# A change to a kernel

A Trainium2 kernel in Tile. Each change is traced through the code before it is run; then its result is given, and at the end why.

## The inputs

From the reference program:

~~~python
D_MODEL = 1024
BATCH = 1
SEQ = 256
DEPTH = 2
N_META = 16
CHUNK = 128
PAD = CHUNK
ROPE_THETA = 10000.0
EPS = 1e-6
LB_FLOOR = 1e-30
RET_HEADS = 4
RET_DK = 128
RET_DV = 256
HG_HEADS = 8
HG_DK = 128
HG_DV = 128
DA_HEADS = 8
DA_DH = 64
DA_DV = 2 * DA_DH
N_BRANCH = 3
BRANCH_WIDTH = 1024
D_FF = 2816
CONV_W = 3
Q_BLOCK = 128
MASK_VALUE = -1e30
RET_QK_W = RET_HEADS * RET_DK
RET_V_W = RET_HEADS * RET_DV
HG_K_W = HG_HEADS * HG_DK
HG_V_W = HG_HEADS * HG_DV
DA_QK_W = DA_HEADS * 2 * DA_DH
DA_V_W = DA_HEADS * DA_DV
IN_SPLITS = (RET_QK_W, RET_QK_W, RET_V_W, RET_V_W, HG_K_W, HG_K_W, HG_V_W, HG_V_W, DA_QK_W, DA_QK_W, DA_V_W, N_BRANCH * D_MODEL)
IN_WIDTH = sum(IN_SPLITS)
F32 = jnp.float32
kernel_name = 'hybrid_retention_hgrn2_diffattn_block'
_drawn_inputs = setup_inputs
def setup_inputs(seed: int = 0) -> dict:
    key = jax.random.key(seed)
    ks = jax.random.split(key, 16)
    def nrm(k, shape, scale):
        return jax.random.normal(k, shape, F32) * scale
    return {
        'x': nrm(ks[0], (BATCH, SEQ, D_MODEL), 1.0),
        'meta': nrm(ks[1], (N_META, D_MODEL), 1.0),
        'norm_mix_g': 1.0 + nrm(ks[2], (DEPTH, D_MODEL), 0.02),
        'w_in': nrm(ks[3], (DEPTH, D_MODEL, IN_WIDTH), D_MODEL ** -0.5),
        'w_branch': nrm(ks[4], (DEPTH, N_BRANCH, BRANCH_WIDTH, D_MODEL), BRANCH_WIDTH ** -0.5),
        'w_out': nrm(ks[5], (DEPTH, D_MODEL, D_MODEL), D_MODEL ** -0.5),
        'hg_lb': nrm(ks[6], (DEPTH, HG_K_W), 0.1),
        'da_lambda': nrm(ks[7], (DEPTH, 4, DA_DH), 0.1),
        'da_subln_g': 1.0 + nrm(ks[8], (DEPTH, DA_DV), 0.02),
        'norm_ffn_g': 1.0 + nrm(ks[9], (DEPTH, D_MODEL), 0.02),
        'w_ffn_in': nrm(ks[10], (DEPTH, D_MODEL, 2 * D_FF), D_MODEL ** -0.5),
        'ffn_conv_w': nrm(ks[11], (DEPTH, CONV_W, 2 * D_FF), CONV_W ** -0.5),
        'ffn_conv_b': nrm(ks[12], (DEPTH, 2 * D_FF), 0.01),
        'w_ffn_out': nrm(ks[13], (DEPTH, D_FF, D_MODEL), D_FF ** -0.5),
        'norm_final_g': 1.0 + nrm(ks[14], (D_MODEL,), 0.02),
    }
def setup_inputs(seed=0):
    import zlib
    import numpy as np
    out = dict(_drawn_inputs(seed))
    spreads = {}
    factors = {'da_subln_g': 4.753,
     'norm_ffn_g': 2.723,
     'ffn_conv_b': 5.683,
     'norm_final_g': 8.311,
     'hg_lb': 8.0}
    for name, (base, spread) in spreads.items():
        noise = np.random.default_rng([zlib.crc32(name.encode()), seed]).standard_normal(out[name].shape)
        drawn = base * np.exp(spread * noise) if base else spread * noise
        out[name] = __import__('jax').numpy.asarray(drawn.astype(out[name].dtype))
    for name, factor in factors.items():
        out[name] = (out[name] * factor).astype(out[name].dtype)
    return out
~~~

## The kernel

This version passes the check below. Parts that the changes do not touch are left out, as marked.

~~~python
import bisect
import heapq
import math
from contextlib import ExitStack
import numpy as np
import concourse.bass as bass
import concourse.tile as tile
from concourse import mybir
from concourse.bass_isa import ReduceOp
F32 = mybir.dt.float32
F32R = mybir.dt.float32r
U8 = mybir.dt.uint8
AF = mybir.ActivationFunctionType
ALU = mybir.AluOpType
PSUM = bass.MemoryType.PSUM
ADD, SUB, MUL = ALU.add, ALU.subtract, ALU.mult
P = 128
DEPTH = 2
META = 16
SEQ = 256
T = META + SEQ
D = 1024
KD = D // P
FF = 2816
FK = FF // P
EPS = 1e-6
THETA = 10000.0
RET_HEADS, RET_DK = 4, 128
DA_DH = 64
MASKED = -1e30
LEVELS = (64, 32, 16, 8, 4, 2, 1)
TAIL = T - 2 * P
BANK = 512
CHUNK_TILES = 8
SLOTS = 14
LEAD = 6.0
MARGIN = 12.0
EARLY = 12.0
DEFER = 4
WARM = 11
MARKS = "+!*"
LATE = 3
HOLD, PULL = 3.0, 8.0
BACK = 0.09
SURE = 0.3
BASE = {"rq": 0, "rk": 4, "rv": 8, "rg": 16, "hq": 24, "hf": 32, "hi": 40, "hg": 48,
        "dq": 56, "dk": 64, "dv": 72, "m0": 80, "m1": 88, "m2": 96}
def _pairs(name, lo, hi):
    return [(name, j) for j in range(lo, hi)]
ORDER = (
    _pairs("hq", 0, 2) + _pairs("hf", 0, 4) + _pairs("hg", 0, 4) + _pairs("hi", 0, 2)
    + [("+hga", 0), ("!hga", 0), ("+hgoa", 0)]
    + _pairs("hq", 2, 4)
    + [("+hgb", 0)]
    + _pairs("rg", 0, 4) + _pairs("rq", 0, 2) + _pairs("rk", 0, 2) + _pairs("hi", 2, 4)
    + _pairs("rv", 0, 4)
    + [("!hgoa", 0), ("+ret", 0)]
    + _pairs("dq", 0, 2) + _pairs("m0", 0, 4)
    + [("!hgb", 0)]
    + _pairs("dv", 0, 2)
    + [("+hgob", 0)]
    + _pairs("dk", 0, 2)
    + [("+daa", 0), ("*b0", 0), ("!ret", 0), ("!hgob", 0)]
    + _pairs("dq", 2, 4) + _pairs("b0", 0, 4) + _pairs("dk", 2, 4) + _pairs("dv", 2, 4)
    + [("+dab", 0)]
    + _pairs("m1", 0, 4)
    + [("*b1", 0)]
    + _pairs("b1", 0, 4)
    + [("*b2", 0), ("!da", 0)]
    + _pairs("m2", 0, 4) + _pairs("b2", 0, 4) + _pairs("wo", 0, 4) + _pairs("fi", 0, 22)
    + _pairs("fo", 0, 4)
)
def _ktiles(name):
    return FK if name == "fo" else KD
def _ks(name):
    ks = list(range(_ktiles(name)))
    if name in BASE or name == "fi":
        return ks
    blocks = [ks[i : i + 4][::-1] for i in range(0, len(ks), 4)]
    if name == "wo":
        blocks[-1] = [5, 4, 7, 6]
    return sum(blocks, [])
def _turns(li):
# ... lines 84 to 87 left out
    if li == 0:
        groups[:2] = [pairs[:2]]
    turned = [[x] for n in (BASE, ("fi",)) for x in [x for x in pairs if x[0] in n][DEFER - 1 : DEFER]]
    out = []
    for group in groups:
        if group == [("fo", 3)]:
            out.append([("fo", 3, k, f) for f in range(2) for k in _ks("fo")])
        else:
# ... lines 96 to 98 left out
            out[-1] += [x + (k, f) for x in group for k in ks[nk // 2 :] for f in range(2)]
            if group in turned:
                out[-1] = out[-1][nk:] + out[-1][:nk]
    if li == DEPTH - 1:
        out.append([("fo", j, k, f) for k in range(FK) for j in range(KD // 2) for f in range(2)])
    return out
STREAM = sum(2 * _ktiles(n) for n, _ in ORDER if n[0] not in MARKS)
LINE = 256
BEGIN = 64
BLOCK = 64
WIDE = 320
ROOM = CHUNK_TILES * P + LINE // 4
T0 = META - 2
FULL = ("rk", "rv", "hf", "hi", "dk", "dv")
APART = (64, 160)
def _places(depth=DEPTH):
# ... lines 115 to 127 left out
    for c in range(0, len(wants), CHUNK_TILES):
        mine = wants[c : c + CHUNK_TILES]
        order, places = list(range(CHUNK_TILES)), [[0] * CHUNK_TILES for _ in range(2)]
        if c // CHUNK_TILES > 1 and None not in mine:
            order.sort(key=lambda i: mine[i][0] % LINE)
        for part in range(2):
            at = 0
# ... lines 135 to 142 left out
def _boxes(*places):
    def box(first, n):
        for inner in (n, 2, 1):
# ... lines 146 to 148 left out
            for at in places:
                at = at[first : first + n]
                one = at[1] - at[0] if inner > 1 else P
                two = at[inner] - at[0] if inner < n else 0
                if one < 1 or two < 0 or any(at[i] != at[0] + i // inner * two + i % inner * one for i in range(n)):
                    break
                dims.append((at[0], two, one))
            if len(dims) == len(places):
                return first, n // inner, inner, dims
# ... lines 158 to 164 left out
def _rope_perm(d):
    out = []
    for q in range(d // 32):
        out += list(range(16 * q, 16 * q + 16))
        out += list(range(d // 2 + 16 * q, d // 2 + 16 * q + 16))
    return np.array(out)
def _columns(name, tile_):
    c = np.arange(tile_ * P, (tile_ + 1) * P)
    if name in ("rq", "rk"):
        return c[_rope_perm(128)]
    if name in ("dq", "dk"):
        p = _rope_perm(64)
        return c[np.concatenate([p, 64 + p])]
    return c
# ... lines 179 to 199 left out
def _rope_tables(d, reps):
    f = np.float32
    inv = f(THETA) ** (-np.arange(0, d, 2, dtype=f) / f(d))
    ang = np.arange(T, dtype=f)[None, :] * inv[:, None].astype(f)
    cos, sin = np.cos(ang).astype(f), np.sin(ang).astype(f)
    perm = _rope_perm(d)
    c = np.concatenate([cos, cos])[perm]
    s = np.concatenate([-sin, sin])[perm]
    return np.tile(c, (reps, 1)), np.tile(s, (reps, 1))
C_COS_R, C_SIN_R, C_COS_D, C_SIN_D, C_MASK, C_IDENT, C_OWN, C_DECT, C_FIRST, C_SUM, C_MAP, C_END = \
    np.cumsum([0, T, T, T, T, T, P, P, P, 4 * META, 4 * META, 2]).tolist()
def _constants():
# ... lines 212 to 219 left out
    def decay(keys, queries):
        gap = (queries[None, :] - keys[:, None]).astype(f)
        d = np.exp(lg[None, :, None] * np.maximum(gap, 0)[:, None, :]) * f(RET_DK ** -0.5)
        return np.where(gap[:, None, :] >= 0, d, 0).astype(f)
# ... lines 224 to 234 left out
    def level(s, keys, queries):
        q, key = np.arange(queries)[None, :], np.arange(keys)[:, None]
        return ((key // (2 * s) == q // s) & (key % (2 * s) < s)).astype(f)
    def odd(keys, queries):
        return (np.arange(keys)[:, None] == 2 * np.arange(queries)[None, :] + 1).astype(f)
    def even(keys, queries):
        return (np.arange(keys)[:, None] == np.arange(queries)[None, :] // 2 * 2).astype(f)
    lev = np.zeros((P, 2 * 64 + 192), f)
    block = [level(s, 32, 16) for s in LEVELS[2:6]] + [odd(32, 16), even(32, 32)]
    lev[:, :112] = np.tile(np.concatenate(block, axis=1), (4, 1))
# ... lines 245 to 247 left out
S_GM, S_GF, S_LB, S_SUB, S_CW, S_CB, S_LAM, S_END = np.cumsum(
    [0, DEPTH * KD, DEPTH * KD, DEPTH * 8, DEPTH, DEPTH * 3 * 2 * FK, DEPTH * 2 * FK,
     DEPTH * 4 * DA_DH]).tolist()
def _small(norm_mix_g, norm_ffn_g, hg_lb, da_subln_g, ffn_conv_w, ffn_conv_b,
           da_lambda):
    def feat(a):
        a = a.reshape(-1, a.shape[-1] // P, P)
        return a.transpose(2, 0, 1).reshape(P, -1)
    parts = [feat(norm_mix_g), feat(norm_ffn_g), feat(hg_lb), feat(da_subln_g),
             feat(ffn_conv_w), feat(ffn_conv_b),
             np.broadcast_to(da_lambda.reshape(1, -1), (P, da_lambda.size))]
    return np.ascontiguousarray(np.concatenate(parts, axis=1))
def _layout(x, meta, norm_mix_g, w_in, w_branch, w_out, hg_lb, da_lambda, da_subln_g,
            norm_ffn_g, w_ffn_in, ffn_conv_w, ffn_conv_b, w_ffn_out, norm_final_g):
    h = np.concatenate([meta, x[0]], axis=0).T.reshape(KD, P, T).transpose(1, 0, 2)
    c, dec, lev = _constants()
    return {
        "h": np.ascontiguousarray(h).reshape(P, KD * T),
        "w": _stream(w_in, w_branch, w_out, w_ffn_in, w_ffn_out),
        "small": _small(norm_mix_g, norm_ffn_g, hg_lb, da_subln_g, ffn_conv_w,
                        ffn_conv_b, da_lambda),
        "const": c, "dec": dec, "lev": lev,
        "gl": np.ascontiguousarray(np.broadcast_to(norm_final_g.reshape(1, D), (P, D))),
    }
class _Op:
    __slots__ = ("engine", "run", "cost", "key", "func", "tiles", "need", "after", "ready", "fed")
    def __init__(self, engine, run, cost, key, func):
        self.engine, self.run, self.cost, self.key, self.func = engine, run, cost, key, func
        self.tiles, self.need, self.after, self.ready, self.fed = set(), 0, [], 0.0, 0.0
class _Plan:
    CROSS = 0.4
    FREE = 0.5
    SWITCH = 1.3
    SETS = {AF.Exp: "le", AF.Ln: "le", AF.Silu: "silu", AF.Sigmoid: "sigmoid"}
    def __init__(self, tc):
        self.tc, self.nc = tc, tc.nc
        self.ops, self.seen, self.tag, self.room = [], {}, {}, {}
        self.key = 0.0
        self.group = None
        self.psum = set()
        self.main = []
    def tile(self, pool, shape, dtype, tag, bufs, name):
        t = pool.tile(shape, dtype, tag=tag, name=name, bufs=bufs)
        n = t.tensor.name
        self.seen[n] = []
        if tag in ("main", "bank", "acc"):
            self.psum.add(n)
        self.tag[n] = tag
        self.room[tag] = bufs
        return t
    def _span(self, ap):
        step = ap.ap[0][0]
        lo = ap.offset % step
        hi = lo + 1 + sum((n - 1) * abs(s) for s, n in ap.ap[1:])
        if ap.tensor.name in self.psum:
            lo, hi = lo // BANK * BANK, -(-hi // BANK) * BANK
        return ap.tensor.name, lo, hi
    def add(self, engine, run, cost, outs, ins, func=None):
        op = _Op(engine, run, cost, self.key, func)
        deps = set()
        for aps, write in ((ins, False), (outs, True)):
            for ap in aps:
                n, lo, hi = self._span(ap)
# ... lines 311 to 330 left out
    def hold(self, *tiles):
        for t in tiles:
            self.ops[-1].tiles.add(t.tensor.name)
    def queue(self, first, last):
        first.need += 1
        last.after.append(first)
    def in_turn(self, ops):
        taken, last = {}, {}
        for op in ops:
            for n in sorted(op.tiles):
                tag = self.tag[n]
                if n in taken:
                    self.queue(op, taken[n])
                    continue
                taken[n] = op
                if last.get(tag, op) is not op:
                    self.queue(op, last[tag])
                last[tag] = op
    def spread(self, ops, a, b):
        total = sum(o.cost + 0.25 for o in ops)
        at = 0.0
        for o in ops:
            o.key = a + (b - a) * at / total
            at += o.cost + 0.25
# ... lines 355 to 372 left out
        def push(op):
            nonlocal count
            count += 1
            heapq.heappush(later[op.engine], (op.ready, count, op))
# ... lines 377 to 379 left out
        def start(op, t):
            want = {}
            for n in op.tiles:
                if n not in held:
                    want[self.tag[n]] = want.get(self.tag[n], 0) + 1
            for tag, k in want.items():
                if len(free[tag]) < k:
                    return None
                t = max(t, sorted(free[tag])[k - 1])
            return t
        def rank(op, t):
            if op.engine == "pe" and op not in mains:
                return op.key - PULL if beside and op.fed + SURE <= t else op.key + HOLD
            late = 8.0 if op.func in self.SETS and self.SETS[op.func] != tables else 0.0
            return op.key + late
# ... lines 395 to 456 left out
    def issue(self):
        order = [None] + self.order()
        with self.tc.manual_schedule():
            for op in order:
                if op is None:
                    self.nc.scalar.preload_act_table_set("natural_log_exp_and_others")
                else:
                    op.run()
class _Engine:
    def __init__(self, plan, engine, name, fixed, each):
        self.plan, self.engine, self.name, self.fixed, self.each = plan, engine, name, fixed, each
    def __getattr__(self, method):
        f = getattr(self.engine, method)
        def call(*args, **kw):
# ... lines 471 to 491 left out
            elif method == "dma_start":
                cost = self.fixed + self.each * n * outs[0].shape[0]
            self.plan.add(self.name, lambda: f(*args, **kw), cost, outs, ins, args[2] if method == "activation" else None)
        return call
class _Weights:
    def __init__(self, plan, pool, w, act, dve, sp):
        self.plan, self.pool, self.w = plan, pool, w
        self.act, self.dve, self.sp = act, dve, sp
        self.used = 0
        self.places = _places()
    def part(self, t, at, two, one, outer, inner):
        return bass.AP(t.tensor, t.offset + at, [list(t.ap[0]), [max(two, 1), outer], [one, inner], [1, P]])
    def next(self):
        c, i = divmod(self.used, CHUNK_TILES)
        self.used += 1
        if i == 0:
            due = self.plan.key
            room = [P, ROOM]
            raw = self.plan.tile(self.pool, [P, CHUNK_TILES * P], F32, "wraw", 3, f"wraw{c}")
            hi = self.plan.tile(self.pool, room, F32R, "whi", 4, f"whi{c}")
            lo = self.plan.tile(self.pool, room, F32R, "wlo", 4, f"wlo{c}")
            self.plan.key = due - LEAD
            pieces = 1 if c > 1 else 2
            for p in range(pieces):
# ... lines 516 to 520 left out
                for first, outer, inner, dims in _boxes(*mine):
                    src = self.part(raw, (p * n + first) * P, inner * P, P, outer, inner)
                    to_hi, to_lo = (self.part(t, *x, outer, inner) for t, x in zip((hi, lo), dims))
                    self.act.activation(to_hi, src, AF.Copy)
                    self.dve.tensor_tensor(out=to_lo, in0=src, in1=to_hi.bitcast(F32), op=SUB)
            self.plan.key = due
            self.cut = hi, lo
        return tuple(t[:, at[i] : at[i] + P] for t, at in zip(self.cut, self.places[c][1]))
    def chunk(self):
        for _ in range(CHUNK_TILES):
            self.next()
        return self.cut
def build(tc, a, depth=DEPTH, probe=None):
    with ExitStack() as ctx:
        plan = _Plan(tc)
        _trace(ctx, tc, plan, a, depth, probe or {})
        plan.issue()
    return plan
def _trace(ctx, tc, plan, a, depth, probe):
# ... lines 540 to 543 left out
    pool = _Engine(plan, nc.gpsimd, "pool", 0.04, 0.85e-3)
    sync = _Engine(plan, nc.sync, "sp", 0.06, 4 / 360e3)
    act_queue = _Engine(plan, nc.scalar, "act", 0.06, 0.0)
    cp = ctx.enter_context(tc.tile_pool(name="cp", bufs=1))
    wp = ctx.enter_context(tc.tile_pool(name="wp", bufs=3))
    sp = ctx.enter_context(tc.tile_pool(name="sp", bufs=SLOTS))
    gp = ctx.enter_context(tc.tile_pool(name="gp", bufs=3))
    tp = ctx.enter_context(tc.tile_pool(name="tp", bufs=2))
    mp = ctx.enter_context(tc.tile_pool(name="mp", bufs=2, space=PSUM))
    bp = ctx.enter_context(tc.tile_pool(name="bp", bufs=2, space=PSUM))
    weights = _Weights(plan, wp, a["w"], act, dve, sync)
    serial = [0]
    def new(pool_, shape, dt, tag, bufs, name):
        serial[0] += 1
        return plan.tile(pool_, shape, dt, tag, bufs, f"{name}_{serial[0]}")
    def fixed(shape, name, dt=F32):
        return new(cp, shape, dt, name, 1, name)
    def slot(name, dt=F32):
        return new(sp, [P, 4 * T], dt, "slot", SLOTS, name)
    def slot4(name, dt=F32):
        return slot(name, dt).rearrange("p (a t) -> p a t", a=4)
    def gate_tile(name):
        return new(gp, [P, KD, T], F32, "gate", 3, name)
    def temp(cols, tag, bufs=2):
        return new(tp, [P, cols], F32, tag, bufs, tag)
    def temp2(tag, bufs=2):
        return temp(2 * T, tag, bufs).rearrange("p (a t) -> p a t", a=2)
    def bank(name):
        return new(bp, [P, 512], F32, "bank", 2, name)
    def acc_bank(name):
        return new(bp, [P, 512], F32, "acc", 2, name)
    def tt(out, x, y, op):
        dve.tensor_tensor(out=out, in0=x, in1=y, op=op)
    def stt(out, x, s, y, op0, op1):
        dve.scalar_tensor_tensor(out=out, in0=x, scalar=s, in1=y, op0=op0, op1=op1)
    def ts(out, x, s1, s2, op0, op1=ALU.bypass):
        dve.tensor_scalar(out=out, in0=x, scalar1=s1, scalar2=s2, op0=op0, op1=op1)
    def pair(t, n=2):
        return t.unsqueeze(1).to_broadcast([t.shape[0], n, t.shape[1]])
    def note(name, t):
        if name in probe:
            sync.dma_start(probe[name], t)
    small = fixed([P, S_END], "small")
    fixed([P, KD], "pad")
    plan.key = -10.0
    sync.dma_start(small[:, :S_LB], a["small"][:, :S_LB])
    h = fixed([P, KD, T], "h")
    for k in range(0, KD, 2):
        plan.key = -9.0 if k == 0 else 1.4 * k - 7.0
        sync.dma_start(h[:, k : k + 2, :].rearrange("p a t -> p (a t)"), a["h"][:, k * T : (k + 2) * T])
    plan.key = 7.0 + EARLY
    sync.dma_start(small[:, S_LB:], a["small"][:, S_LB:])
    plan.key = 12.0 + EARLY
    const = fixed([P, C_END], "const")
    sync.dma_start(const, a["const"])
    ident = const[:, C_IDENT : C_IDENT + P]
    masks = fixed([P, 5 * 64], "masks", U8)
    lev = masks[:, : 2 * 64]
    inner = masks[:64, 2 * 64 :]
    lev_f = slot("levf")[:, : 5 * 64]
    sync.dma_start(lev_f, a["lev"])
    plan.key = 18.0 + EARLY
    dve.tensor_copy(masks, lev_f)
    plan.key = -5.0
    def ones(value, name):
        t = fixed([P, P], name)
        pool.memset(t, value)
        return t
    ones_d = ones(1.0 / D, "ones_d")
    plan.key = -9.5
    warm = bank("warm")
    for _ in range(WARM):
        pe.matmul(warm[:, :P], ones_d, ones_d, start=True, stop=True)
    plan.key = -5.0
    eps = fixed([P, 1], "eps")
# ... lines 619 to 622 left out
    def x_tile(k, folded):
        return tuple(t[:, k % 4, :] for t in xs[1 if k >= 4 else 2 if folded else 0])
# ... lines 625 to 627 left out
    def lambda_init(li):
        return 0.8 - 0.6 * math.exp(-0.3 * li)
    def parameters():
# ... lines 631 to 643 left out
        ts(floor, lbp, 1e-30, None, ALU.max)
        lp = small[:, S_LAM:S_END].rearrange("p (m two d) -> p m two d", two=2, d=DA_DH)
        pr = temp(2 * T, "two_c", 1)[:, : 2 * DEPTH * DA_DH].rearrange("p (m d) -> p m d", d=DA_DH)
        sl = temp(8, "p8")[:, : 2 * DEPTH]
        tt(pr, lp[:, :, 0, :], lp[:, :, 1, :], MUL)
        dve.tensor_reduce(out=sl, in_=pr, axis=mybir.AxisListType.X, op=ADD)
        act.activation(sl, sl, AF.Exp)
        for li in range(DEPTH):
# ... lines 652 to 656 left out
    def rsqrt(out, ms, scale=1.0):
        act.activation(out, ms, AF.Ln, bias=eps, scale=scale)
        act.activation(out, out, AF.Exp, scale=-0.5)
    class Norm:
        def __init__(self, g, first=0, adds=dve):
            self.g, self.first, self.adds = g, first, adds
            self.acc = temp2("sum", 1)[:, :, first:]
            self.rest = None
            self.folded = False
            self.pairs = 0
        def take(self, ks):
            for k in ks:
                hi, lo = x_tile(k, False)
                act.activation(hi, h[:, k, :], AF.Identity, scale=self.g[:, k : k + 1])
                stt(lo, h[:, k, :], self.g[:, k : k + 1], hi.bitcast(F32), MUL, SUB)
        def square(self, ks):
            x = h[:, ks[0] : ks[-1] + 1, self.first :]
            if ks[0] == 0:
                act.activation(self.acc, x, AF.Square)
                return
            sq = temp2("two_c", 1)[:, : len(ks), self.first :]
            act.activation(sq, x, AF.Square)
            if ks[-1] == KD - 1 and len(ks) == 1:
                self.rest = sq[:, 0, :]
            else:
                acc = self.acc[:, : len(ks), :]
                self.adds.tensor_tensor(out=acc, in0=acc, in1=sq, op=ADD)
        def mean(self):
            tt(self.acc[:, 0, :], self.acc[:, 0, :], self.acc[:, 1, :], ADD)
            self.ps = bank("ms")[:, self.first : T]
            pe.matmul(self.ps, ones_d, self.acc[:, 0, :], start=True, stop=self.rest is None)
        def finish(self):
            if self.rest is None:
                self.mean()
            else:
                pe.matmul(self.ps, ones_d, self.rest, start=False, stop=True)
            rsqrt(rstd[:, self.first :], self.ps)
        def next(self):
            self.pairs += 1
            if self.pairs != DEFER + 1:
                return
            self.folded = True
            ys = []
            for k in range(KD):
# ... lines 701 to 705 left out
                plan.key = clock[0] - 6.0 + 0.7 * k
                hi, lo = x_tile(k, True)
                act.activation(hi, y, AF.Identity, scale=self.g[:, k : k + 1])
                stt(lo, y, self.g[:, k : k + 1], hi.bitcast(F32), MUL, SUB)
    def le_set():
        silus = [op for op in plan.ops if op.func == AF.Silu]
        op = plan.add("act", None, 0.0, [], [], AF.Ln)
        for before in silus:
            plan.queue(op, before)
    clock = [0.0]
    ahead = []
    def products(xs, name, j, t0=0):
# ... lines 718 to 721 left out
        tiles = turns.pop(0)
        main = lambda: new(mp, [P, 2, 512], F32, "main", 2, "main")[:, :, t0:T]
        ps = {i: main() for i in sorted({x[1] for x in tiles})}
        to = {x: ps[x[0]][:, x[1], :] for x in {x[1::2] for x in tiles}}
        if (name, j) == ("fo", 3):
            to[j, 1] = main()[:, 1, :]
        cost = 3 * ((T - t0) / 2400 + 0.003)
        left = dict.fromkeys(to, _ktiles(name))
        for _, i, k, f in tiles:
            hi, lo = (x[:, t0:] for x in xs(k))
            begun = left[i, f] < _ktiles(name)
            left[i, f] -= 1
            plan.key = clock[0]
            wh, wl = weights.next()
            def run(o=to[i, f], wh=wh, wl=wl, hi=hi, lo=lo, first=not begun, last=left[i, f] == 0):
                nc.tensor.matmul(o, wh, hi, start=first, stop=False)
                nc.tensor.matmul(o, wh, lo, start=False, stop=False)
                nc.tensor.matmul(o, wl, hi, start=False, stop=last)
            plan.main.append(plan.add("pe", run, cost, [to[i, f]], [wh, wl, hi, lo]))
            clock[0] += cost
        plan.key = clock[0] - 1.0
        if (name, j) == ("fo", 3):
            return [to[j, f] for f in range(2)]
        ahead.extend(ps[i] for i in ps if i != j)
        return ps[j]
    def evacuate(out, ps):
        factor = pair(rstd[:, T - ps.shape[2] :])
        if norm.folded:
            act.activation(out, ps, AF.Copy)
        elif norm.adds is pool and norm.pairs == 1:
            act.activation(out, ps, AF.Copy)
            plan.key += 2.0
            pool.tensor_tensor(out=out, in0=out, in1=factor, op=MUL)
        else:
            tt(out, ps, factor, MUL)
    def rotate(out, ps, table):
        t0 = T - ps.shape[2]
        sh = temp2("two_c", 1)[:, :, t0:]
        dve.stream_shuffle(sh, ps, mask=[(i + 16) % 32 for i in range(32)])
        tt(out, ps, pair(const[:, 2 * table * T + t0 : (2 * table + 1) * T]), MUL)
        tt(sh, sh, pair(const[:, (2 * table + 1) * T + t0 : (2 * table + 2) * T]), MUL)
        tt(out, out, sh, ADD)
    def split(hi, lo, x):
        act.activation(hi, x, AF.Copy)
        tt(lo, x, hi.bitcast(F32), SUB)
    def to_tokens(src, vt, e):
        pt = bank("vt").rearrange("p (f c e) -> p f c e", f=2, c=2)
        for f in range(2):
            for c in range(2):
                pe.transpose(pt[:, f, c, :], src[:, f, c * P : (c + 1) * P], ident)
        for f in range(2):
            act.activation(vt[:, :, e + f * P : e + (f + 1) * P], pt[:, f], AF.Copy)
    def tail_tokens(tails):
        pm = bank("vm")
        pe.transpose(pm[:, :P], tails, ident)
        vs = temp(P, "vs", 4)
        act.activation(vs, pm[:, :P], AF.Copy)
        return vs
    def inverse(r, sq, n):
        pool.partition_all_reduce(r, sq, P, ReduceOp.add)
        rsqrt(r, r, 1.0 / n)
    def split_blocks(name, blocks, t0):
        his, los = [], []
        for x in blocks:
            hi, lo = slot4(name + "hi", F32R), slot4(name + "lo", F32R)
            split(hi[:, :, t0:], lo[:, :, t0:], x[:, :, t0:])
            his.append(hi)
            los.append(lo)
        return lambda k: (his[k // 4][:, k % 4, :], los[k // 4][:, k % 4, :])
    for li in range(depth):
        last = li == depth - 1
        turns = _turns(li)
        t0 = T0 if last else 0
        if li == 0:
            norm = Norm(small[:, S_GM : S_GM + KD], adds=pool)
            for k in range(KD):
                plan.key = 1.4 * k - 4.0
                norm.take([k])
            for j in range(4):
                plan.key = 1.0 + 2.5 * j
                norm.square([2 * j, 2 * j + 1])
            norm.finish()
            plan.key = 45.0 + EARLY
            parameters()
        st = {}
        def ret_tail():
            q, k = (st[n][:, :, 2 * P :].unsqueeze(1).to_broadcast([P, 2, 4, TAIL]) for n in ("rq", "rk"))
            ks = temp(P, "tw")
            twice = lambda t: t.rearrange("p (e h t) -> p e h t", e=2, h=4)
            pool.tensor_copy(twice(ks), k)
            s1 = bank("s1")[:, :P]
            pe.matmul(twice(s1), ks, q, start=True, stop=True)
            w = temp(P, "tw")
            tt(w, s1, const[:, C_DECT : C_DECT + P], MUL)
            o = acc_bank("ro")[:, :P]
            pe.matmul(o, st["rvs"], w, start=True, stop=True)
            st["ro"] = temp(P, "tw")
            act.activation(st["ro"], o, AF.Copy)
        def ret_head(hd):
            q, k, vt, gate = st["rq"], st["rk"], st["rvt"], st["rg"]
            if hd == 0:
                st["dec"] = slot4("dec")
                sync.dma_start(st["dec"].rearrange("p h t -> p (h t)"), a["dec"])
            dec = st["dec"][:, hd, :]
            s1 = bank("s1")
            a1 = temp(T + P + TAIL, "wts")
            parts = ((0, t0, t0, dec[:, t0:]), (P, P, T, dec[:, : P + TAIL]))
            for k0, q0, at, _ in parts:
                pe.matmul(s1[:, at : at + T - q0], k[:, hd, k0 : k0 + P], q[:, hd, q0:], start=True, stop=True)
                plan.hold(a1)
            for _, q0, at, by in parts:
# ... lines 833 to 835 left out
            for e in range(2):
                o = os[e]
                ec = slice((hd * 2 + e) % 4 * P, (hd * 2 + e) % 4 * P + P)
                v = vt[(hd * 2 + e) // 4]
                pe.matmul(o[:, t0:T], v[:, 0, ec], a1[:, t0:T], start=True, stop=False)
                pe.matmul(o[:, P:T], v[:, 1, ec], a1[:, T : T + P + TAIL], start=False, stop=True)
            for e in range(2):
                i = (e * 4 + hd) * TAIL
# ... lines 844 to 854 left out
        def hg_heads(b):
            hs = range(4)
            col = lambda t, hd: t[:, li, 4 * b + hd : 4 * b + hd + 1]
            k, q = st[f"hf{b}"], st[f"hq{b}"]
            total = st[f"he{b}"]
# ... lines 860 to 874 left out
            def halves(t, s, end=2 * P):
                return t[:, :, :end].rearrange("p h (n two s) -> p h n two s", two=2, s=s)
            def right(t, s):
                return halves(t, s, t.shape[2])[:, :, :, 1, :]
            def fill(out, mask, x):
                s = out.shape[3]
                mask = mask.rearrange("p (n s) -> p n s", s=s).unsqueeze(1).to_broadcast([P, 8, 16 // s, s])
                dve.copy_predicated(out, mask, x.rearrange("p g (n s) -> p g n s", s=s))
            def blocks(calls, out, *moving):
                def run():
                    for o, keys, x in calls:
                        nc.tensor.matmul(o, keys, x, start=True, stop=True)
                plan.add("pe", run, 0.02 * len(calls) + 0.3, [out], [k, *moving])
            def quarters(out, moving, x):
                return blocks([(out[32 * t : 32 * t + 32, 2 * hd + c], k[:, hd, c * P + 32 * t : c * P + 32 * t + 32], x(hd, c, t))
                               for hd in hs for c in range(2) for t in range(4)], out, moving)
            extra = slot("extra")
            odd = extra[:, : 8 * P].rearrange("p (h c t) -> p h c t", h=4, c=2)
            act.activation(qt2[:, :, 8:], right(q[:, :, tail], 1)[:, :, :, 0], AF.Copy)
            act.activation(odd[:, :, :, 64:], q[:, :, : 2 * P].rearrange("p h (c n two) -> p h c n two", c=2, two=2)[:, :, :, :, 1], AF.Copy)
            tt(right(q, 1), right(q, 1), right(total, 1), MUL)
            room, at0 = slot("tot"), 0
            for i, s in reversed(list(enumerate(LEVELS))):
                pl = bank("lev")
                wide = pl[:, :256].rearrange("p (g t) -> p g t", g=8)
                some = pl[:, :128].rearrange("p (g t) -> p g t", g=8)
                tokens = lambda c, t: slice(c * P + 32 * t, c * P + 32 * t + 32)
                if s == 1:
                    quarters(wide, q, lambda hd, c, t: q[:, hd, tokens(c, t)])
                    dve.copy_predicated(near, lev[:, 80:112].unsqueeze(1).to_broadcast([P, 8, 32]), wide)
                elif s == 2:
                    act.activation(odd[:, :, :, :64].rearrange("p h c (n s) -> p h c n s", s=2),
                                   q[:, :, : 2 * P].rearrange("p h (c n two s) -> p h c n two s", c=2, two=2, s=2)[:, :, :, :, 1, :], AF.Copy)
                    quarters(wide.rearrange("p g (two t) -> p g two t", two=2), odd,
                             lambda hd, c, t: odd[:, hd, c, :].rearrange("p (two t) -> p two t", two=2)[:, :, 16 * t : 16 * t + 16])
                    fill(right(near, 2), lev[:, 48:64], wide[:, :, :16])
                    fill(right(near, 1), lev[:, 64:80], wide[:, :, 16:])
                elif s < 32:
                    quarters(some.rearrange("p g (n s) -> p g n s", s=s), q, lambda hd, c, t: right(q[:, hd : hd + 1, tokens(c, t)], s)[:, 0])
                    fill(right(near, s), lev[:, 16 * (i - 2) : 16 * (i - 1)], some)
                elif s == 32:
                    for t in range(4):
                        here = slice(32 * t, 32 * t + 32)
                        act.activation(at[here, :, : 2 * P].rearrange("p h (c t) -> p h c t", c=2)[:, :, :, here],
                                       near[here].rearrange("p (h c) t -> p h c t", c=2), AF.Copy)
                    far = some.rearrange("p (h two) t -> p h (two t)", two=2)
                    blocks([(far[64 * n + 32 * c : 64 * n + 32 * c + 32, hd], k[:, hd, c * P + 64 * n : c * P + 64 * n + 32],
                             q[:, hd, c * P + 64 * n + 32 : c * P + 64 * n + 64]) for hd in hs for n in range(2) for c in range(2)], far, q)
                    for n in range(2):
                        for c in range(2):
                            x = far[64 * n + 32 * c : 64 * n + 32 * c + 32]
                            to = at[64 * n : 64 * n + 32, :, c * P + 64 * n + 32 : c * P + 64 * n + 64]
                            if c:
                                act.activation(to, x, AF.Copy)
                            else:
                                dve.tensor_copy(to, x)
                else:
# ... lines 932 to 935 left out
                    for hd in hs:
                        keys = lambda t: k[:, hd, t : t + 32]
                        lanes = [slice(t, t + 32) for t in range(0, P, 32)]
                        calls += [(far[lanes[t], hd, :64], keys(t // 2 * P + t % 2 * 32), q[:, hd, t // 2 * P + 64 : t // 2 * P + P]) for t in range(4)]
                        calls += [(far[lanes[t], hd, 64:], keys(P + 32 * t), last_q[:, hd, :] if t < 2 else q[:, hd, tail]) for t in range(4)]
                    blocks(calls, far, q, last_q)
                    dve.tensor_copy(at[:64, :, 64:P], far[:64, :, :64])
                    act.activation(at[:64, :, P + 64 : 2 * P], far[64:, :, :64], AF.Copy)
                    act.activation(at[:, :, tail], far[:, :, 64:], AF.Copy)
                if s <= 8:
                    act.activation(kt[:, 6 - i, :, :], k[:, :, tail], AF.Copy)
                    if s == 1:
                        act.activation(qt1, q[:, :, tail], AF.Copy)
                    else:
                        to = {2: qt2[:, :, :8], 4: qt4, 8: qt8}[s]
                        act.activation(to.rearrange("p h (n s) -> p h n s", s=s), right(q[:, :, tail], s), AF.Copy)
                end = 2 * P if s > 8 else T
                n = end // (2 * s)
                both = total[:, :, : 2 * n].rearrange("p h (n two) -> p h n two", two=2)
                first = both[:, :, :, 0:1]
                if s == 1:
                    qr = q.rearrange("p h (n two) -> p h n two", two=2)
                    tt(qr, qr, first.to_broadcast([P, 4, n, 2]), MUL)
                else:
# ... lines 960 to 967 left out
            for i, cols in enumerate((slice(0, 128), slice(128, 192))):
                pe.matmul(pm[:, cols], kt[:, 2 * i : 2 * i + 2].rearrange("p l h t -> p (l h t)"), qt[:, cols], start=True, stop=True)
            dve.copy_predicated(am[:64], inner[:, :64], pm[:64, :64])
            low = pm[64:, 64:128].rearrange("p (h t) -> p h t", h=4)
            for s, c, x in ((2, 64, low[:, :, :8]), (1, 96, low[:, :, 8:]), (4, 128, pm[:64, 128:160]), (8, 160, pm[64:, 160:192])):
                if s > 2:
                    x = x.rearrange("p (h t) -> p h t", h=4)
                split_q = lambda t: t.rearrange("p h (n s) -> p h n s", s=s)
                lm = inner[:, c : c + 32].rearrange("p (h t) -> p h t", h=4)
                dve.copy_predicated(right(amh, s), split_q(lm), split_q(x))
            tt(q[:, :, tail], q[:, :, tail], total[:, :, 1:2].to_broadcast([P, 4, TAIL]), MUL)
            ax = temp(4 * (P + TAIL), "ax", 1).rearrange("p (h t) -> p h t", h=4)
            for g in range(2):
                px = bank("px")[:, : 2 * (P + TAIL)].rearrange("p (h t) -> p h t", h=2)
                for j in range(2):
                    pe.matmul(px[:, j, :], k[:, 2 * g + j, :P], q[:, 2 * g + j, P:], start=True, stop=True)
                act.activation(ax[:, 2 * g : 2 * g + 2, :], px, AF.Copy)
            return lambda: hg_outputs(b, am, at, ax)
        def hg_outputs(b, am, at, ax):
            vt = st[f"hvt{b}"]
            pt = bank("ht")[:, : 4 * TAIL]
            pe.matmul(pt, st[f"hvs{b}"], am, start=True, stop=True)
            inside = temp(4 * TAIL, "am", 3)
            act.activation(inside, pt, AF.Copy)
            for hd in range(4):
                g = st["hg"][:, 4 * b + hd, t0:]
                o = acc_bank("ho")
                ec = slice(hd * P, hd * P + P)
                pe.matmul(o[:, t0:P], vt[:, 0, ec], at[:, hd, t0:P], start=True, stop=False)
                pe.matmul(o[:, P:T], vt[:, 0, ec], ax[:, hd, :], start=False, stop=False)
                pe.matmul(o[:, P:T], vt[:, 1, ec], at[:, hd, P:], start=False, stop=True)
                tt(o[:, 2 * P : T], o[:, 2 * P : T], inside[:, hd * TAIL : (hd + 1) * TAIL], ADD)
                sq = temp(T, "hsq")
# ... lines 1001 to 1006 left out
        def da_first(b):
# ... lines 1008 to 1013 left out
            for m in range(2):
                half = slice(64 * m, 64 * m + 64)
                act.activation(qs.rearrange("p (h m q) -> p h m q", h=4, m=2)[half, :, m, :], q[half, :, :META], AF.Copy)
            pool.memset(w, 0.0)
            s = bank("ds")
            pe.matmul(s[:, : 4 * META].rearrange("p (h k) -> p h k", h=4), qs, k[:, :, :META], start=True, stop=True)
            dve.tensor_tensor_reduce(out=p, in0=s[:, : 4 * META], in1=const[:, C_FIRST:C_SUM], scale=1.0,
                                     scalar=-3e38, op0=ADD, op1=ALU.max, accum_out=nm)
# ... lines 1022 to 1024 left out
            tt(cf, cf, fmap[:, li : li + 1], MUL)
            dve.tensor_reduce(out=w[:, :META], in_=p.rearrange("p (h k) -> p k h", h=4), axis=mybir.AxisListType.X, op=ADD)
            ts(w[:, :META], w[:, :META], cf, None, MUL)
            wt = bank("wt")
            pe.matmul(wt[:, : 4 * META], w, const[:, C_SUM:C_MAP], start=True, stop=True)
            st[f"dw{b}"] = temp(4 * META, "am", 3)
            act.activation(st[f"dw{b}"], wt[:, : 4 * META], AF.Copy)
            st[f"dt{b}"], st[f"do{b}"] = (temp(P, n, 1).rearrange("p (g h t) -> p g h t", g=2, h=4) for n in ("dt", "dot"))
        def da_head(b, hd):
            q, k, vt, out = st[f"dq{b}"], st[f"dk{b}"], st[f"dvt{b}"], st[f"da{b}"]
            scale = DA_DH ** -0.5
            a1 = temp(T + P + TAIL, "wts")
            pool.tensor_copy(a1[:, :META], st[f"dw{b}"][:, hd * META : (hd + 1) * META])
            tiles = ((META + P, T, 0), (META, META + P, T))
            sb = [temp(2 * T, tag) for tag in ("two_a", "two_b")]
            ss = [bank("ds") for _ in range(2)]
            red = temp(12, "dm")
            nm, sm, cf = (red[:, 4 * i : 4 * i + 4].rearrange("p (t m) -> p t m", m=2) for i in range(3))
            def scores():
                for q0, nk, at in tiles:
                    for m in range(2):
                        half = slice(64 * m, 64 * m + 64)
                        nc.tensor.matmul(ss[m][:, at : at + nk], q[half, hd, q0 : q0 + P], k[half, hd, :nk], start=True, stop=True)
            plan.add("pe", scores, 0.95, [x[:, : T + P + META] for x in ss], [q[:, hd, :], k[:, hd, :]])
            plan.hold(*sb, a1)
# ... lines 1050 to 1066 left out
            w = sb[0]
            wt = bank("wt")
            def turn(wt=wt, w=w):
                for i, c in enumerate((0, P, T)):
                    nc.tensor.transpose(wt[:, i * P : (i + 1) * P], w[:, c : c + P], ident)
            plan.add("pe", turn, 0.33, [wt[:, : 3 * P]], [w[:, : T + P]])
            act.activation(a1[:, META + P : T + P], wt[:, : 2 * P], AF.Copy)
            act.activation(a1[:, META : META + P], wt[:, 2 * P : 3 * P], AF.Copy)
            for g, c in ((0, 2 * P), (1, T + P)):
                pool.tensor_copy(st[f"dt{b}"][:, g, hd, :], w[:, c : c + TAIL])
            o = acc_bank("do")
            ec = slice(hd * P, hd * P + P)
            pe.matmul(o[:, t0:T], vt[:, 0, ec], a1[:, t0:T], start=True, stop=False)
            pe.matmul(o[:, P + META : T], vt[:, 1, ec], a1[:, T : T + P], start=False, stop=True)
            for g, c in ((0, 2 * P), (1, P)):
                act.activation(st[f"do{b}"][:, g, hd, :], o[:, c : c + TAIL], AF.Copy)
            sub_norm(out[:, hd, t0 : 2 * P], o[:, t0 : 2 * P])
        def sub_norm(out, o):
            n = o.shape[1]
            sq = temp(T, "hsq")[:, :n]
            act.activation(sq, o, AF.Square)
            r = temp(T, "hr")[:, :n]
            inverse(r, sq, P)
            stt(out, o, subg[:, li : li + 1], r, MUL, MUL)
# ... lines 1091 to 1104 left out
        jobs, chains = [], {}
        def behind(f, until, apart=1):
            plan.group = ops = []
            rest = f()
            plan.group = None
            plan.in_turn(ops)
            mine = chains.setdefault(until[:2], [])
            mine.append(ops)
            if len(mine) > apart:
                plan.queue(ops[0], mine[-1 - apart][-1])
            jobs.append((until, clock[0], ops))
            return rest
        def settle(name):
            mine = [x for x in jobs if x[0] == name]
            jobs[:] = [x for x in jobs if x[0] != name]
            n = len(mine)
            for i, (_, begin, ops) in enumerate(mine):
                begin = max(begin, mine[0][1])
                span = clock[0] - MARGIN - begin
                step = span / (n + 1)
                plan.spread(ops, begin + i * step, begin + (i + 2) * step if n > 1 else begin + span)
        def block(name):
            if name not in st:
                st[name] = slot4(name)
            return st[name]
        def values(ps, vt, e):
            src = temp2("vsrc")
            evacuate(src, ps)
            plan.key += 2.0
            to_tokens(src, vt, e)
            return src
# ... lines 1136 to 1164 left out
                def run(o=o, wh=wh, wl=wl, gh=gh, gl=gl, end=k == FK - 1):
                    nc.tensor.matmul(o, gh, wh, start=False, stop=False)
                    nc.tensor.matmul(o, gl, wh, start=False, stop=False)
                    nc.tensor.matmul(o, gh, wl, start=False, stop=end)
# ... lines 1169 to 1345 left out
def kernel(**inputs):
# ... lines 1347 to 1351 left out
    for name, v in arrays.items():
        feed[f"in_{name}"] = v
        args[name] = nc.dram_tensor(f"in_{name}", v.shape, mybir.dt.from_np(v.dtype), kind="ExternalInput").ap()
    args["out"] = nc.dram_tensor("out", (P, 2 * D), F32, kind="ExternalOutput").ap()
# ... lines 1356 to 1361 left out
~~~

## The check

Each version is built for the chip and then run in the instruction-level simulator with its race detector on. The run must end, and the outputs must be finite and agree with the reference within bounds. A version can fail by a data race, a semaphore race, a deadlock, NaN or inf, wrong values, a read of memory that it has not written, or a refusal by the build. The simulator fills memory that was never written with NaN and refuses most reads of bytes that still belong to an earlier tile. Tile gives a tile its slot at its first write; tiles of one tag take their slots in the order in which the code first writes them, while other ready work may be reordered; a deadlock over slots is found when the kernel is built.

## Change 1, to the kernel above

~~~diff
--- before.py
+++ after.py
@@ -10,6 +10,8 @@
 F32 = mybir.dt.float32
 F32R = mybir.dt.float32r
 U8 = mybir.dt.uint8
+BF16 = mybir.dt.bfloat16
+U16 = mybir.dt.uint16
 AF = mybir.ActivationFunctionType
 ALU = mybir.AluOpType
 PSUM = bass.MemoryType.PSUM
@@ -32,7 +34,7 @@
 TAIL = T - 2 * P
 BANK = 512
 CHUNK_TILES = 8
-SLOTS = 14
+SLOTS = 12
 LEAD = 6.0
 MARGIN = 12.0
 EARLY = 12.0
@@ -765,12 +767,19 @@
         act.activation(hi, x, AF.Copy)
         tt(lo, x, hi.bitcast(F32), SUB)
     def to_tokens(src, vt, e):
-        pt = bank("vt").rearrange("p (f c e) -> p f c e", f=2, c=2)
+        def planes(name):
+            return new(tp, [P, 2, 4 * P], BF16, name, 2, name)
+        words = lambda t: t.bitcast(U16)
+        by_half = lambda t: words(t).rearrange("p c (x two) -> p c x two", two=2)
+        apart, turned = planes("apart"), planes("turned")
+        for i in range(2):
+            pool.tensor_copy(words(apart[:, i]).rearrange("p (f x) -> p f x", f=2), by_half(src[:, :, : 2 * P])[:, :, :, i])
+        for i in range(2):
+            sync.dma_start(turned[:, i].rearrange("p (b x) -> p b x", x=P), apart[:, i], transpose=True)
         for f in range(2):
-            for c in range(2):
-                pe.transpose(pt[:, f, c, :], src[:, f, c * P : (c + 1) * P], ident)
-        for f in range(2):
-            act.activation(vt[:, :, e + f * P : e + (f + 1) * P], pt[:, f], AF.Copy)
+            for i in range(2):
+                pool.tensor_copy(by_half(vt[:, :, e + f * P : e + (f + 1) * P])[:, :, :, i],
+                                 words(turned[:, i, 2 * P * f : 2 * P * (f + 1)]).rearrange("p (c x) -> p c x", c=2))
     def tail_tokens(tails):
         pm = bank("vm")
         pe.transpose(pm[:, :P], tails, ident)
~~~

### Trace

1. The diff, in order.
 - New names `BF16` and `U16`.
 - `SLOTS` 14 → 12: the bufs of tag "slot", and the plan's room for it.
 - `to_tokens` loses the `bank("vt")` tile, four PE transposes and two ScalarE copies.
 - It gains tags "apart" and "turned" in `tp`, [128, 2, 512] bf16, 2 bufs each.
 - It gains two GpSimd copies src→apart, two SP transposing DMAs apart→turned, and four GpSimd copies turned→vt.

2. Space. A slot is 4·272·4 = 4352 B per partition, so two fewer frees 8704 B. An "apart" tile is 2·512·2 = 2048 B, and two tags of two bufs take 8192 B. The net is 512 B less, so a kernel that fitted still fits. One PSUM use of tag "bank" disappears, and the tag remains for others.

3. Shapes of the split. `src[:, :, : 2 * P]` is [128, 2, 256] fp32. Viewed as U16 it is [128, 2, 512], and `by_half(...)[:, :, :, i]` is [128, 2, 256] with step 2. The output `words(apart[:, i])` is [128, 512], split to [128, 2, 256]. Shapes agree. Offsets are multiples of 2 bytes, legal for uint16. A uint16 value stays below 2^24, so a pass through fp32 keeps it exact. Both operands are SBUF, so GpSimd is allowed: `src` is the `temp2("vsrc")` tile.

4. The transpose. The source `apart[:, i]` is [128, 512] bf16. The destination `turned[:, i]` viewed [128, 4, 128] would hold block b transposed at b·128. The Trainium skill asks for HWDGE, an SBUF destination, 2-byte dtype, partitions a multiple of 16 and 32-byte alignment. SP is HWDGE; 128 is a multiple of 16; plane 1 lies 1024 B into the tile; slots are 2048 B. It does not say how a three-dimensional destination is read, but block-by-block placement is the likely arrangement of 512 transposed rows over 128 partitions.

5. Does the order of (f, c) survive? Column f·256 + c·128 + p of `apart` is token c·128+p of tile f. Block b = 2f + c, so `turned[p, i, 256f + 128c + x]` is half i of `src[x, f, 128c+p]`. For f = 0 the read is columns 0..255, viewed c = 0, 1; for f = 1, columns 256..511. The destination is `vt[:, c, e + f·128 + x]`, half i. The old code wrote `pt[p, f, c, x] = src[x, f, c·128+p]` to the same place. Values match bit for bit. Both halves of every word that the old copies wrote are written: f 0,1 × i 0,1.

6. Are two transposing streams in flight together? All printed transposing DMAs come from `sync`. The other printed `sync.dma_start` calls are plain, and none from ACT with transpose is visible. The language serializes such streams in any case. One stream has no cross-stream hazard, and turned→vt waits for DMA completion through the generated semaphores.

7. Do the raw bits upset anything? Plane 0 holds the low 16 mantissa bits of fp32, seen as bf16. About one pattern in 256 has an all-ones exponent, so NaN and inf patterns certainly occur in `apart` and `turned`. The GpSimd accesses view them as U16, so no arithmetic meets them. Only the DMA sees bf16, and source and destination dtype are equal, so it moves bytes without a cast. A finiteness test on bf16 DMA operands would trip here; no printed line shows one applied to a plain move. This remains a risk, not a finding.

8. The plan's own dependencies. `_span` counts elements of the view and has no byte scaling. The vt write for e = 256, f = 0 begins at U16 element 512 and runs to about 1791. The reader `v[:, 0, 256:384]` is counted in fp32 elements, [256, 384). They do not overlap, although the bytes do. So the plan misses that edge.

9. Does the missed edge reorder the issue? For `v[:, 0, 0:128]` the e = 0 writes still overlap, and reads of `v[:, 1, ...]` start at 512 or more and overlap later writes. The unprotected ones are reads at c = 0 of columns 256..511. In the retention heads these belong to hd = 1 or 3, and such a matmul also needs `a1`, after scores and decay. In `hg_outputs` the read follows all of `hg_heads`. For `dvt` they are heads 2 and 3, behind earlier heads' work. The vt writes carry a key near clock + 1 and cost a few microseconds; the consumers' keys are spread later by `settle`. A read planned ahead of its write is possible in principle, but the printed keys point the other way. Once issued in that order, Tile tracks real bytes and supplies the semaphore wait.

10. The src side of the same mismatch. `evacuate` writes fp32 elements 0..543, and the U16 view spans 0..1055 over the two planes. These overlap, so the edge exists. "apart" and "turned" are used with 2-byte views only, and their spans are consistent.

11. Twelve slots. Slot users in print include four per `split_blocks` of eight tiles, `dec`, `extra`, `tot`, and the blocks of `block`. `start` returns None when a tag has too few free, so the planner postpones. Whether some set needs more than twelve at once depends on left-out lines (order, hg_heads, final part of the trace). No printed set reaches thirteen that must coexist, though pressure grows and a stall without release would be a deadlock.

12. New tags with 2 bufs. One `to_tokens` call writes apart, then turned, then reads turned. Each tile's last reader lies inside that call: that of apart writes turned, and that of turned needs only vt. Neither tag holds while waiting for its own successor, so two bufs cannot cycle among themselves. If vt lacks a slot, the chain waits for the slot tag, which leads back to step 11.

13. Removed waits. The old chain's PE and ScalarE waits on the PSUM bank go with that bank. `ident` keeps other users. The new GpSimd neighbours work on their own partitions; the transposition is done by the DMA, so no core reads another core's output without a semaphore.

14. Weighing. No certain fault appears. The riskiest new access is the bf16 transposing DMA of raw low halves, closed by the U16 views on either side and by the equal dtypes. Next come the slot reduction and the missed plan edge of step 8. The forecast is a pass, with deadlock, NaN detection and an early read as the remaining risks.

Verdict before the run: it passes the check (chance of passing: 60 in 100).

### Result

The version produced NaN or inf.

~~~text
NonfiniteError: apart_56_197 has 241 nan elements, 0.36773681640625%
~~~

## Trying a fix

Step 7 describes the fault but calls it a risk. The 241 NaN elements at 0.36773681640625% imply 65536 elements: one 128 by 512 plane of `apart_56_197`, declared `BF16`. Likely it is plane 0. The repair must type raw halves as integers in both tiles, so source and destination still match.

~~~diff
--- before.py
+++ after.py
@@ -769,5 +769,5 @@
     def to_tokens(src, vt, e):
         def planes(name):
-            return new(tp, [P, 2, 4 * P], BF16, name, 2, name)
+            return new(tp, [P, 2, 4 * P], U16, name, 2, name)
         words = lambda t: t.bitcast(U16)
         by_half = lambda t: words(t).rearrange("p c (x two) -> p c x two", two=2)
~~~

Both tiles and both DMA operands become uint16, in which no bit pattern is NaN, while the fp32 values remain checked once both halves are in `vt`. Byte counts, alignment and edges stay as they were. The new risk is a transposing DMA that accepts only bf16 or fp16. The missed plan edge of step 8, which reaches column 128 too for f = 1, and the twelve slots may still show. A pass is somewhat likelier than not. Chance of passing: 64 in 100.

The patched version passed the check.

The run confirms that the simulator accepts uint16 for the transposing DMA; the patched version was not run on a chip. The patch only quiets the check: it moves the same bytes in the same order and gives up no overlap. "must type raw halves as integers in both tiles" is too strong, since `words` on the two DMA operands is another place that the code offers.

## Why change 1 failed

The message reports NaN elements in `apart_56_197`, the bf16 source of the transposing DMA. The bytes of a low half are not a number, and the checker refuses NaN patterns under a float type even where a DMA only moves them. Before the change `pe.transpose` and `act.activation` moved whole fp32 words.

Only the checker objects, as far as a page settles it: in the Trainium skill's "DMA: Bandwidth & Descriptors", a cast needs differing dtypes. That page lists bf16 and fp16 for 2-byte transposes; neither version was run on a chip.

The trace in hindsight. Step 7 reached the cause and then let it go with "no printed line shows one applied to a plain move". That rests on an absence, while the check as described names "NaN or inf" as a failure without limiting it to the outputs. Step 14 called this access "closed by the U16 views on either side", although neither view covers the DMA itself.

The space sum of step 2 holds. The span mismatch of step 8, if `e` is 256 and `vt` is fp32 with 512 columns per plane, remains in the patched version, whose `by_half(vt...)` write is still a U16 view; that version passed the simulator, which shows nothing of a chip. Twelve slots remain there too. Step 9's list of unprotected reads is too short under the same layout of `vt`: the f = 1 write of e = 0 begins at U16 element 256, so a read at c = 0 of columns 128..255, counted as [128, 256), misses that write as well.

To carry over. When a change splits fp32 words into 16-bit halves, check the dtype under which every instruction, DMAs included, touches the low half. A float-typed operand there can hold NaN patterns, and these trip this checker when a DMA reads them as its source, even though the bytes are only moved.
